# A change to a kernel

A Trainium2 kernel in Tile for eight cores. Each change is traced through the code before it is run; then its result is given, and at the end why.

## The inputs

From the reference program:

~~~python
D_MODEL = 1024
BATCH = 1
SEQ = 512
DEPTH = 2
HEAD_DIM = 64
SWA_HEADS = 6
SWA_KV_HEADS = 2
SWA_GROUP = SWA_HEADS // SWA_KV_HEADS
SWA_WINDOW = 128
DIL_WINDOWS = (128, 512, 2048)
DIL_RATES = (1, 4, 16)
DIL_GROUPS = 3
DIL_HEADS_PER_GROUP = 2
DIL_HEADS = DIL_GROUPS * DIL_HEADS_PER_GROUP
MEM_HEADS = 4
MEM_LEN = 256
N_BUCKETS = 32
MAX_DISTANCE = 2048
SELF_HEADS = SWA_HEADS + DIL_HEADS
FFN_DIM = 2816
BLOCK = 128
N_BRANCH = 3
N_SANDWICH = 6
EPS = 1e-6
A_Q = SWA_HEADS * HEAD_DIM
A_KV = SWA_KV_HEADS * HEAD_DIM
B_W = DIL_HEADS * HEAD_DIM
C_W = MEM_HEADS * HEAD_DIM
P_IN = A_Q + 2 * A_KV + 3 * B_W + C_W
kernel_name = "hybrid_swa_dilated_memory_macaron_block"
_drawn_inputs = setup_float32
def setup_float32(seed: int = 0) -> dict:
    key = jax.random.key(0)
    ks = jax.random.split(key, 20)
    f32 = jnp.float32
    def nrm(k, shape, fan_in):
        return jax.random.normal(k, shape, f32) * (fan_in ** -0.5)
    return {
        "x": jax.random.normal(ks[0], (BATCH, SEQ, D_MODEL), f32),
        "mem": jax.random.normal(ks[1], (BATCH, MEM_LEN, D_MODEL), f32),
        "rel_bias": 0.5 * jax.random.normal(ks[2], (N_BUCKETS, SELF_HEADS), f32),
        "norm_gain": 1.0 + 0.05 * jax.random.normal(ks[3], (DEPTH, N_SANDWICH, D_MODEL), f32),
        "mem_norm_gain": 1.0 + 0.05 * jax.random.normal(ks[4], (DEPTH, D_MODEL), f32),
        "w_ffn1_in": nrm(ks[5], (DEPTH, D_MODEL, 2 * FFN_DIM), D_MODEL),
        "w_ffn1_out": nrm(ks[6], (DEPTH, FFN_DIM, D_MODEL), FFN_DIM),
        "w_in": nrm(ks[7], (DEPTH, D_MODEL, P_IN), D_MODEL),
        "sinks": 0.5 * jax.random.normal(ks[8], (DEPTH, SWA_HEADS), f32),
        "w_mem_kv": nrm(ks[9], (DEPTH, D_MODEL, 2 * C_W), D_MODEL),
        "w_gate": nrm(ks[10], (DEPTH, D_MODEL, N_BRANCH * D_MODEL), D_MODEL),
        "b_gate": 0.01 * jax.random.normal(ks[11], (DEPTH, N_BRANCH, D_MODEL), f32),
        "w_br_a": nrm(ks[12], (DEPTH, A_Q, D_MODEL), A_Q),
        "w_br_b": nrm(ks[13], (DEPTH, B_W, D_MODEL), B_W),
        "w_br_c": nrm(ks[14], (DEPTH, C_W, D_MODEL), C_W),
        "w_o": nrm(ks[15], (DEPTH, D_MODEL, D_MODEL), D_MODEL),
        "w_ffn2_in": nrm(ks[16], (DEPTH, D_MODEL, 2 * FFN_DIM), D_MODEL),
        "w_ffn2_out": nrm(ks[17], (DEPTH, FFN_DIM, D_MODEL), FFN_DIM),
    }
def setup_float32(seed=0):
    import zlib
    import numpy as np
    out = dict(_drawn_inputs(seed))
    spreads = {}
    factors = {'sinks': 5.46, 'b_gate': 8.0}
    for name, (base, spread) in spreads.items():
        noise = np.random.default_rng([zlib.crc32(name.encode()), seed]).standard_normal(out[name].shape)
        drawn = base * np.exp(spread * noise) if base else spread * noise
        out[name] = __import__('jax').numpy.asarray(drawn.astype(out[name].dtype))
    for name, factor in factors.items():
        out[name] = (out[name] * factor).astype(out[name].dtype)
    return out
def setup_inputs():
    return {k: jnp.asarray(v).astype(jnp.bfloat16) for k, v in setup_float32(0).items()}
~~~

## The kernel

This version passes the check below. Parts that the changes do not touch are left out, as marked.

~~~python
import numpy as np
from contextlib import ExitStack
from concourse import mybir, bass
BF = mybir.dt.bfloat16
F32 = mybir.dt.float32
ALU = mybir.AluOpType
ACT = mybir.ActivationFunctionType
AX = mybir.AxisListType
EPS = 1e-6
NEG = -1e30
RG = [list(range(8))]
H = 352
MT = [(0, 128), (128, 128), (256, 96)]
DEPTH = 2
TOP, LEN = 511, 1024
def input_shard_spec():
    A = ("core_a", "core_b", "hbm")
    return {
        "w_ffn1_out": (None, A, None),
        "w_ffn2_out": (None, A, None),
        "w_gate": (None, None, A),
        "w_mem_kv": ("core_a", None, ("core_b", "hbm")),
        "mem_norm_gain": ("core_a", None),
    }
def _take(g, n):
    for _ in range(n):
        if next(g, 1) is not None:
            return
        yield
def _bucket(dist):
    max_exact = 16
    d = np.maximum(dist, 1).astype(np.float32)
    large = max_exact + (np.log(d / np.float32(max_exact)) / np.float32(np.log(2048 / max_exact))
                         * np.float32(16)).astype(np.int32)
    large = np.minimum(large, 31)
    return np.where(dist < max_exact, dist, large)
def _onehot(valid):
    oh = np.zeros((33, LEN), np.float32)
    for u in range(LEN):
        d = TOP - u
        if valid(d):
            oh[_bucket(np.array([d]))[0], u] = 1.0
        else:
            oh[32, u] = 1.0
    return oh
def _consts():
    import ml_dtypes
    bf = ml_dtypes.bfloat16
    oh = np.concatenate([
        _onehot(lambda d: 0 <= d <= 127),
        _onehot(lambda d: 0 <= d <= 128),
        _onehot(lambda d: d >= 0 and d % 4 == 0 and d <= 512),
        _onehot(lambda d: d >= 0 and d % 16 == 0 and d <= 2048),
    ], axis=1).astype(bf)
    idx = np.arange(128)
    ident = np.eye(128, dtype=np.float32)
    flip = np.zeros((128, 128), np.float32)
    flip[idx, (idx // 32) * 32 + 31 - idx % 32] = 1.0
    perm = np.zeros((128, 128), np.float32)
    perm[idx, (idx % 4) * 32 + idx // 4] = 1.0
    pair = (idx[:, None] % 32 == idx[None, :] % 32).astype(np.float32) / 1024
    pair0 = (idx[:, None] // 4 == idx[None, :] % 32).astype(np.float32) / 1024
    fold = (idx[:, None] // 64 * 32 + idx[:, None] % 32 == np.arange(64)[None, :]).astype(np.float32)
    blk = (idx[:, None] // 32 % 2 == idx[None, :] // 64).astype(np.float32)
    return oh, np.concatenate([ident, flip, perm, blk, fold], axis=1).astype(bf), np.concatenate([pair0, pair], axis=1)
def kernel(tc, ins, outs):
    nc = tc.nc
    out = outs[0]
    oh_np, id_np, pair_np = _consts()
    oh_d = nc.inline_tensor(oh_np, name="c_onehot")
    id_d = nc.inline_tensor(id_np, name="c_ident")
    pr_d = nc.inline_tensor(pair_np, name="c_pair")
    vec_d = nc.dram_tensor("bias_vecs", [12, LEN], BF)
    pid = nc.sync.partition_id()
    g3, g6 = (pid >= 3), (pid >= 6)
    o_q1 = 128 * pid - 64 * ((pid >= 1) + (pid >= 2)) + 384 * g3 + 768 * g6
    o_q2 = o_q1 + 192 - 128 * g3
    o_kv = 128 * pid + 384 + 512 * (pid >= 1) - 896 * (pid >= 4) + 768 * (pid >= 5)
    o_q1 = o_q1.with_bounds(min_val=0, max_val=1920)
    o_q2 = o_q2.with_bounds(min_val=64, max_val=1984)
    o_kv = o_kv.with_bounds(min_val=384, max_val=1664)
    DEP = mybir.DependencyInfo(mybir.DependencyClass.Sync, mybir.DependencyReason.DATA)
    with ExitStack() as es:
        cp = es.enter_context(tc.sbuf_pool(name="const", bufs=1))
        wp = es.enter_context(tc.sbuf_pool(name="wts", bufs=1))
        fw = es.enter_context(tc.sbuf_pool(name="ffnw", bufs=2))
        xp = es.enter_context(tc.sbuf_pool(name="xchg", bufs=1))
        wk = es.enter_context(tc.sbuf_pool(name="work", bufs=1))
        pp = es.enter_context(tc.psum_pool(name="mm", bufs=3))
        pt = es.enter_context(tc.psum_pool(name="tp", bufs=1))
        def mmt(h, shape=(128, 512), dt=F32):
            return pp.tile(list(shape), dt, name=f"mm{h}", tag=f"mm{h}")
        def tpt(h, shape, dt=BF):
            return pt.tile(list(shape), dt, name=f"tp{h}", tag=f"tp{h}")
        def wt(h, name, shape, dt, bufs=1):
            return wk.tile(list(shape), dt, name=f"{name}{h}", tag=f"{name}{h}", bufs=bufs)
        warm = cp.tile([128, 1], F32, name="warm")
        nc.vector.memset(warm[:], 0.0)
        nc.scalar.activation(warm[:], warm[:], ACT.Exp)
        x, xbs = [], []
        for h in range(2):
            xb = wt(h, "xb", (128, 256), BF)
            src = ins["x"][0, bass.ds(pid * 32 + 256 * h, 32), :].rearrange("t (f c) -> (t f) c", f=4)
            nc.sync.dma_start(out=xb[:], in_=src)
            xbs.append(xb)
            if h == 0:
                pairs = cp.tile([128, 256], F32, name="pairs")
                nc.sync.dma_start(out=pairs[:], in_=pr_d[:, :])
                idf = cp.tile([128, 576], BF, name="idf")
                nc.sync.dma_start(out=idf[:], in_=id_d[:, :])
        ident, flip, perm = idf[:, 0:128], idf[:, 128:256], idf[:, 256:384]
        blk, fold = idf[:, 384:512], idf[:, 512:576]
        pair0, pairm = pairs[:, 0:128], pairs[:, 128:256]
        grow = cp.tile([104, 128], BF, name="grow")
        nc.scalar.dma_start(out=grow[0:96, :], in_=ins["norm_gain"].rearrange("l i (k p) -> (l i k) p", p=128))
        nc.scalar.dma_start(out=grow[96:104, :], in_=ins["mem_norm_gain"].rearrange("l (k p) -> (l k) p", p=128))
        relb = cp.tile([33, 12], BF, name="relb")
        nc.vector.memset(relb[32:33, :], NEG)
        nc.scalar.dma_start(out=relb[0:32, :], in_=ins["rel_bias"][:, :])
        oht = wp.tile([33, 4 * LEN], BF, name="oht")
        nc.scalar.dma_start(out=oht[:], in_=oh_d[:, :])
        pending = []
        def pace(inst, n=1):
            for _ in range(n):
                if pending:
                    d = pending.pop(0)()
                    tc.add_manual_dep(d.ins, inst.ins.name, DEP, reason="pace weight loads")
        def queue_load(o, i):
            pending.append(lambda: nc.sync.dma_start(out=o, in_=i))
        def load_ffn(l, which):
            win, wout = ins[f"w_ffn{which}_in"], ins[f"w_ffn{which}_out"]
            wi = fw.tile([128, 8, 2, H], BF, name="wi", tag="wi")
            src = win[l].rearrange("(k p) (two n) -> p k two n", p=128, two=2)
            for k in [*range(0, 8, 2), *range(1, 8, 2)]:
                queue_load(wi[:, k], src[:, k, :, bass.ds(pid * H, H)])
            wo = fw.tile([128, 3, 1024], BF, name="wo", tag="wo")
            for m, (o, n) in enumerate(MT):
                queue_load(wo[0:n, m, :], wout[l, o:o + n, :])
            return wi, wo
        def load_in(l):
            src = ins["w_in"][l].rearrange("(k p) n -> p k n", p=128)
            tq = wp.tile([128, 8, 2, 64], BF, name="w_q", tag="w_q", bufs=2)
            tk = wp.tile([128, 8, 128], BF, name="w_kv", tag="w_kv", bufs=2)
            for k in range(0, 8, 4):
                queue_load(tk[:, k:k + 4], src[:, k:k + 4, bass.ds(o_kv, 128)])
            for k in range(0, 8, 4):
                for a, o in enumerate((o_q1, o_q2)):
                    queue_load(tq[:, k:k + 4, a], src[:, k:k + 4, bass.ds(o, 64)])
            g = wp.tile([128, 8, 384], BF, name="w_g", tag="w_g", bufs=2)
            src = ins["w_gate"][l].rearrange("(k p) n -> p k n", p=128)
            for k in range(0, 8, 2):
                queue_load(g[:, k:k + 2], src[:, k:k + 2])
            return tk, tq, g
        def load_out(l):
            br = wp.tile([128, 8, 1024], BF, name="w_br", tag="w_br")
            for hh in range(2):
                queue_load(br[64 * hh:64 * hh + 64, 0:3, :],
                           ins["w_br_a"][l, 192 * hh:192 * hh + 192, :].rearrange("(i d) n -> d i n", d=64))
            b = ins["w_br_b"][l].rearrange("(k p) n -> p k n", p=128)
            for k in range(3):
                queue_load(br[:, 3 + k, :], b[:, k])
            b = ins["w_br_c"][l].rearrange("(k p) n -> p k n", p=128)
            for k in range(2):
                queue_load(br[:, 6 + k, :], b[:, k])
            o = wp.tile([128, 8, 1024], BF, name="w_o", tag="w_o")
            src = ins["w_o"][l].rearrange("(k p) n -> p k n", p=128)
            for k in range(8):
                queue_load(o[:, k], src[:, k])
            return br, o
        ffn_w = load_ffn(0, 1)
        while pending:
            pending.pop(0)()
        ones128 = cp.tile([128, 128], BF, name="ones128")
        nc.gpsimd.memset(ones128[:], 1.0)
        mhalf = cp.tile([128, 1], F32, name="mhalf")
        nc.gpsimd.memset(mhalf[:], -0.5)
        evec = cp.tile([128, 8], F32, name="evec")
        nc.gpsimd.memset(evec[:], 0.0)
        for j, e in ((0, 4 * EPS), (3, EPS), (4, EPS), (7, EPS)):
            nc.gpsimd.memset(evec[:, j:j + 1], e)
        s3 = [cp.tile([128, 1], F32, name=f"s3{h}") for h in range(2)]
        Qbs = []
        for h in range(2):
            Qb = cp.tile([128, 8, 2, 32], BF, name=f"Qb{h}")
            nc.gpsimd.memset(Qb[:], 0.0)
            Qbs.append(Qb)
        for h in range(2):
            t = cp.tile([128, 256], F32, name=f"x{h}")
            px = mmt(h, (128, 256))
            nc.tensor.matmul(px[:], lhsT=perm, rhs=xbs[h][:], start=True, stop=True)
            nc.vector.tensor_copy(t[:], px[:])
            x.append(t)
        gps = tpt(1, (128, 104))
        nc.tensor.transpose(gps[:], grow[:], ident[0:104, 0:104])
        gT = cp.tile([128, 104], F32, name="gT")
        nc.vector.tensor_copy(gT[:], gps[:])
        behind = {}
        res_last = [None]
        def after(what, inst):
            d = behind.pop(what, None)
            if d is not None:
                tc.add_manual_dep(inst.ins, d.ins.name,
                                  mybir.DependencyInfo(mybir.DependencyClass.NoSync, mybir.DependencyReason.DATA),
                                  reason="issue order")
        def square_of(src, h):
            with tc.high_priority():
                junk = wt(h, "junk", (128, 256), BF)
                ss = wt(h, "ss", (128, 1), F32)
                nc.scalar.activation(junk[:], src, ACT.Square, accum_out=ss[:])
            return ss
        def rstd_of(ss, eps, h, pairm=pairm):
            with tc.high_priority():
                p = tpt(h, (128, 1), F32)
                nc.tensor.matmul(p[:], lhsT=pairm, rhs=ss[:], start=True, stop=True)
                v = wt(h, "var", (128, 1), F32)
                nc.vector.tensor_scalar_add(v[:], p[:], eps)
                r = wt(h, "rstd", (128, 1), F32)
                nc.gpsimd.tensor_tensor(out=r[:], in0=v[:], in1=mhalf[:], op=ALU.pow)
            return r
        def scaled(r, h):
            with tc.high_priority():
                xn = wt(h, "xn", (128, 256), BF)
                after("xn", nc.vector.tensor_scalar_mul(xn[:], x[h][:], r))
            return xn
        def send_h(xn, l, i, h):
            hgs = []
            hT = wt(h, "hT", (128, 2, 4, 32), BF)
            c0 = (l * 6 + i) * 8
            with tc.high_priority():
                tp = tpt(h, (128, 2, 128))
                for j in range(2):
                    nc.tensor.transpose(tp[:, j, :], xn[:, 128 * j:128 * j + 128], ident)
                for j in range(2):
                    i_ = nc.vector.tensor_tensor(
                        out=hT[:, j], in0=tp[:, j].rearrange("p (f t) -> p f t", f=4),
                        in1=gT[:, c0:c0 + 8].rearrange("p (f j) -> p j f", f=4)[:, j].unsqueeze(2).to_broadcast([128, 4, 32]),
                        op=ALU.mult)
                    after("hT", i_)
            for j in range(2):
                hg = xp.tile([128, 8, 4, 32], BF, name=f"hg{h}{j}", tag=f"hg{h}{j}")
                exchange([(hg[:], hT[:, j], "repeat", "R p k t -> S p R k t")], 2 * h + j)
                hgs.append(hg)
            return [hgs[k % 2][:, :, k // 2, :] for k in range(8)]
        def exchange(pairs, stream):
            with tc.collective(replica_groups=RG, shared_outs=[p[0] for p in pairs], sems=1, stream=stream) as cc:
                (s,) = cc.sems
                inc = 0
                for (dst, src, kind, pat) in pairs:
                    inc += cc.remote_dma_broadcast_einops(dst, src, remote_sem=s, sizes={"j": 8} if "(j p)" in pat else None, **{kind: pat})
                cc.wait_inc(s, inc, acquire=[p[0] for p in pairs])
        def ffn_in(hg, wts, h, res):
            wi, wo = wts
            hid = wt(h, "hid", (128, 3, 256), BF)
            res["hid"] = hid
            def proj(dst, two, m, ks, first=True):
                o, n = MT[m]
                for k in ks:
                    last = nc.tensor.matmul(dst[0:n], lhsT=wi[:, k, two, o:o + n], rhs=hg[k],
                                            start=(first and k == 0), stop=(k == 7), skip_group_check=True)
                return last
            def glu_a(t, pa):
                with tc.high_priority():
                    nc.scalar.activation(t, pa, ACT.Tanh, scale=0.5)
                    nc.vector.scalar_tensor_tensor(out=t, in0=t, scalar=1.0, in1=pa, op0=ALU.add, op1=ALU.mult)
            def glu_b(t, pb, o):
                with tc.high_priority():
                    nc.vector.tensor_tensor(out=o, in0=t, in1=pb, op=ALU.mult)
            EV, OD = range(0, 8, 2), range(1, 8, 2)
            pa, pb = mmt(h), mmt(h)
            t = wt(h, "glu", (128, 512), F32)
            for p, two in ((pa, 0), (pb, 1)):
                for m in range(2):
                    last = proj(p[:, 256 * m:256 * m + 256], two, m, EV, m == 0)
                pace(last)
                yield
            for p, two in ((pa, 0), (pb, 1)):
                for m in range(2):
                    last = proj(p[:, 256 * m:256 * m + 256], two, m, OD)
                pace(last)
                if two == 0:
                    glu_a(t[:], pa[:])
                else:
                    glu_b(t[:], pb[:], hid[:, 0:2, :].rearrange("p m t -> p (m t)"))
                yield
            pa2, pb2 = mmt(h, (128, 256)), mmt(h, (128, 256))
            t2 = wt(h, "pn", (128, 256), F32)
            pace(proj(pa2, 0, 2, [*EV, *OD]))
            glu_a(t2[0:96], pa2[0:96])
            yield
            pace(proj(pb2, 1, 2, [*EV, *OD]))
            glu_b(t2[0:96], pb2[0:96], hid[0:96, 2, :])
            yield
        def ffn_out(res, wts, h):
            wi, wo = wts
            hid = res["hid"]
            part = xp.tile([128, 2, 8, 128], BF, name=f"part{h}", tag=f"part{h}")
            res["recv"] = []
            def mms(po, c, sg, ms):
                for m in ms:
                    o, n = MT[m]
                    for s in range(4):
                        t0 = 32 * (4 * sg + s)
                        for f in range(4):
                            last = nc.tensor.matmul(po[32 * f:32 * f + 32, s, :], lhsT=hid[0:n, m, t0:t0 + 32],
                                                    rhs=wo[0:n, m, 256 * f + 128 * c:256 * f + 128 * c + 128],
                                                    start=(m == 0 and s == 0), stop=(m == 2),
                                                    tile_position=(0, 32 * f), skip_group_check=True)
                return last
            def done(po, c, sg):
                if sg and c:
                    nc.vector.tensor_copy(part[:, c, 4 * sg:4 * sg + 4, :], po[:])
                else:
                    nc.scalar.copy(part[:, c, 4 * sg:4 * sg + 4, :], po[:])
            def send(c):
                recv = xp.tile([128, 8, 128], BF, name=f"recv{h}{c}", tag=f"recv{h}{c}")
                exchange([(recv[:], part[:, c], "rearrange", "R p S c -> S p R c")], 2 * h + c)
                res["recv"].append(recv)
            pos = [mmt(h, (128, 4, 128)) for _ in range(2)]
            for sg in range(2):
                mms(pos[sg], 0, sg, (0, 1))
                yield
            for sg in range(2):
                last = mms(pos[sg], 0, sg, (2,))
                done(pos[sg], 0, sg)
            pace(last)
            send(0)
            yield
            for sg in range(2):
                po = mmt(h, (128, 4, 128))
                last = mms(po, 1, sg, (0, 1, 2))
                done(po, 1, sg)
                if sg == 0:
                    yield
            pace(last)
            send(1)
            yield
        def stats(y, c0, n, l, ii, coef, nxt, h, res):
            if c0 == 0:
                res["yg"] = wt(h, "pn", (128, 256), F32)
                res["st"] = []
            yg = res["yg"][:, c0:c0 + n]
            st = wt(h, f"st{len(res['st'])}", (128, 3), F32)
            res["st"].append(st)
            with tc.high_priority():
                j1 = wt(h, "junk", (128, 256), BF)
                nc.vector.scalar_tensor_tensor(out=yg, in0=y, scalar=coef, in1=gB[:, l, ii, c0:c0 + n], op0=ALU.mult, op1=ALU.mult)
                nc.scalar.activation(j1[:, 0:n], y, ACT.Square, accum_out=st[:, 0:1])
                if nxt is not None:
                    j2 = wt(h, "xn", (128, 256), BF)
                    nc.scalar.activation(j1[:, 0:n], yg, ACT.Square, accum_out=st[:, 2:3])
                    nc.vector.scalar_tensor_tensor(out=j2[:, 0:n], in0=x[h][:, c0:c0 + n], scalar=2.0, in1=yg,
                                                   op0=ALU.mult, op1=ALU.mult, accum_out=st[:, 1:2])
        def norms(ev, nxt, h, res):
            sts = res["st"]
            with tc.high_priority():
                p = tpt(h, (128, 4), F32)
                if nxt is None:
                    for j, st in enumerate(sts):
                        nc.tensor.matmul(p[:, 0:1], lhsT=pairm, rhs=st[:, 0:1], start=(j == 0), stop=(j == len(sts) - 1))
                else:
                    nc.tensor.matmul(p[:, 3:4], lhsT=pairm, rhs=s3[h][:], start=True, stop=True, skip_group_check=True)
                    for j, st in enumerate(sts):
                        nc.tensor.matmul(p[:, 0:3], lhsT=pairm, rhs=st[:], start=False, stop=(j == len(sts) - 1), skip_group_check=True)
                n = 1 if nxt is None else 4
                v = wt(h, "var", (128, 4), F32)
                nc.vector.tensor_tensor(out=v[:, 0:n], in0=p[:, 0:n], in1=ev[:, 0:n], op=ALU.add)
                r = wt(h, "rstd", (128, 3), F32)
                nc.gpsimd.tensor_tensor(out=r[:, 0:1], in0=v[:, 0:1], in1=mhalf[:], op=ALU.pow)
                if nxt is None:
                    xo = res["xo"] = wt(h, "xn", (128, 256), BF)
                    nc.vector.scalar_tensor_tensor(out=xo[:], in0=res["yg"][:], scalar=r[:, 0:1], in1=x[h][:], op0=ALU.mult, op1=ALU.add)
                    return
                nc.vector.scalar_tensor_tensor(out=r[:, 1:2], in0=v[:, 2:3], scalar=r[:, 0:1], in1=v[:, 1:2], op0=ALU.mult, op1=ALU.add)
                nc.vector.scalar_tensor_tensor(out=r[:, 1:2], in0=r[:, 1:2], scalar=r[:, 0:1], in1=v[:, 3:4], op0=ALU.mult, op1=ALU.add)
                nc.vector.tensor_scalar_max(r[:, 1:2], r[:, 1:2], EPS)
                nc.gpsimd.tensor_tensor(out=r[:, 2:3], in0=r[:, 1:2], in1=mhalf[:], op=ALU.pow)
# ... lines 377 to 382 left out
            yield
        def sum_x2(h):
            j = wt(h, "junk", (128, 256), BF)
            nc.scalar.activation(j[:], x[h][:], ACT.Square, accum_out=s3[h][:])
        def ffn_post(res, l, which, h, nxt):
            ii = 0 if which == 1 else 2
            for c in range(2):
                y = tpt(h, (128, 128), F32) if c == 0 else mmt(h, (128, 128))
                for r in range(8):
                    last = nc.tensor.matmul(y[:], lhsT=ident, rhs=res["recv"][c][:, r, :], start=(r == 0), stop=(r == 7), skip_group_check=True)
                res_last[0] = last
                stats(y[:], 128 * c, 128, l, ii, 0.5, nxt, h, res)
                yield
            yield from norms(evec[:, 0:4], nxt, h, res)
        bias = []
        def prep_bias_vecs():
            for ty, (h0, h1) in enumerate(((0, 6), (6, 8), (8, 10), (10, 12))):
                n = h1 - h0
                vs = wt(0, "bv", (6, LEN), BF, bufs=3)
                for c in range(0, LEN, 512):
                    pv = mmt(1)
                    nc.tensor.matmul(pv[0:n, :], lhsT=relb[:, h0:h1], rhs=oht[:, ty * LEN + c:ty * LEN + c + 512],
                                     start=True, stop=True)
                    nc.scalar.copy(vs[0:n, c:c + 512], pv[0:n, :])
                nc.sync.dma_start(out=vec_d[h0:h1, :], in_=vs[0:n, :])
                yield
        def prep_bias():
            for h in range(2):
                nk = 256 * (h + 1)
                b = cp.tile([128, 3, nk], BF, name=f"bias{h}")
                for part_, (r0, hs, step_) in enumerate(((0, 3, 1), (6, 1, 2))):
                    for a in range(2):
                        base = vec_d[r0 + hs * a, bass.ds(TOP - 31 - 256 * h - pid * 32, nk)]
                        src = bass.AP(base.tensor, base.offset, [[1, 32], [step_ * LEN, 3], [1, nk]])
                        o0 = 64 * part_ + 32 * a
                        nc.sync.dma_start(out=b[o0:o0 + 32, :, :], in_=src)
                bias.append(b)
        memkv = cp.tile([128, 8, 256], BF, name="memkv")
        vcs = []
        def prep_mem():
            scr = wp.tile([128, 7168], BF, name="scr2")
            memT = scr[:, 0:2048].rearrange("p (k m) -> p k m", k=8)
            mkv = scr[:, 2048:3072].rearrange("p (k n) -> p k n", k=8)
            mbs = [scr[:, 3072 + 1024 * mt:4096 + 1024 * mt] for mt in range(2)]
            for mt in range(2):
                nc.sync.dma_start(out=mbs[mt], in_=ins["mem"][0, 128 * mt:128 * mt + 128, :])
            nc.sync.dma_start(out=mkv, in_=ins["w_mem_kv"][0].rearrange("(k p) n -> p k n", p=128))
            yield
            mns = []
            for mt in range(2):
                mn = scr[:, 5120 + 1024 * mt:6144 + 1024 * mt]
                ss = wt(mt, "mss", (128, 1), F32)
                tc.keep_in_program_order(nc.scalar.activation(mn, mbs[mt], ACT.Square, accum_out=ss[:]))
                r = wt(mt, "mr", (128, 1), F32)
                tc.keep_in_program_order(nc.vector.tensor_scalar(out=r[:], in0=ss[:], scalar1=1.0 / 1024, scalar2=EPS,
                                                                 op0=ALU.mult, op1=ALU.add))
                nc.gpsimd.tensor_tensor(out=r[:], in0=r[:], in1=mhalf[:], op=ALU.pow)
                nc.vector.tensor_scalar_mul(mn, mbs[mt], r[:])
                mns.append(mn)
                yield
            for mt in range(2):
                for hf in range(2):
                    tp = tpt(1, (128, 4, 128))
                    for j in range(4):
                        k = 4 * hf + j
                        nc.tensor.transpose(tp[:, j, :], mns[mt][:, 128 * k:128 * k + 128], ident)
                    nc.vector.tensor_tensor(
                        out=memT[:, 4 * hf:4 * hf + 4, 128 * mt:128 * mt + 128], in0=tp[:],
                        in1=gT[:, 96 + 4 * hf:100 + 4 * hf].unsqueeze(2).to_broadcast([128, 4, 128]), op=ALU.mult)
                    yield
            pk = mmt(0, (128, 256))
            for k in range(8):
                nc.tensor.matmul(pk[:], lhsT=mkv[:, k, :], rhs=memT[:, k, :], start=(k == 0), stop=(k == 7))
            ms = wt(1, "ms", (128, 256), BF)
            nc.scalar.copy(ms[:], pk[:])
            exchange([(memkv[:], ms[:], "repeat", "R p c -> S p R c")], 4)
            yield
            for l in range(2):
                vc = cp.tile([128, 2, 256], BF, name=f"vc{l}")
                tp = mmt(1, (128, 2, 256), BF)
                for mt in range(2):
                    for v in range(2):
                        nc.tensor.transpose(tp[:, mt, 128 * v:128 * v + 128], memkv[:, 4 * l + 2 + v, 128 * mt:128 * mt + 128], ident)
                nc.vector.tensor_copy(vc[:], tp[:])
                vcs.append(vc)
                yield
        gB = cp.tile([128, 2, 3, 256], BF, name="gB")
        brow = cp.tile([6, 128], BF, name="brow")
        nsink = cp.tile([64, 6], F32, name="nsink")
        bT = cp.tile([128, 6], F32, name="bT")
        snk = cp.tile([64, 6], BF, name="snk")
        def prep_small():
            ng = ins["norm_gain"]
            for f in range(4):
                base = ng[0, 1, 256 * f:256 * f + 256]
                src = bass.AP(base.tensor, base.offset, [[0, 32], [2048, 6], [1, 256]])
                nc.sync.dma_start(out=gB[32 * f:32 * f + 32].rearrange("p l i c -> p (l i) c"), in_=src)
            for l in range(2):
                nc.sync.dma_start(out=brow[3 * l:3 * l + 3, :],
                                  in_=ins["b_gate"][l].rearrange("i (k p) -> (i k) p", p=128)[bass.ds(pid * 3, 3), :])
            for hh in range(2):
                base = ins["sinks"][0, 3 * hh:3 * hh + 3]
                nc.sync.dma_start(out=snk[32 * hh:32 * hh + 32, :].rearrange("p (l i) -> p l i", l=2),
                                  in_=bass.AP(base.tensor, base.offset, [[0, 32], [6, 2], [1, 3]]))
        def prep_bT():
            tc.keep_in_program_order(nc.vector.tensor_scalar_mul(nsink[:], snk[:], -1.0))
            bps = tpt(1, (128, 6))
            nc.tensor.transpose(bps[:], brow[:], ident[0:6, 0:6])
            nc.vector.tensor_scalar_mul(bT[:], bps[:], 0.5)
        KV = xp.tile([128, 2, 8, 256], BF, name="KV")
        Vt = xp.tile([128, 2, 2, 4, 128], BF, name="Vt")
        def mix_kvq(s, h, w_kv, w_q):
            hg = s["hg"]
            kvp, qp = mmt(h, (128, 256)), mmt(h, (128, 256))
            EV, OD = range(0, 8, 2), range(1, 8, 2)
            def kv(ks_):
                for k in ks_:
                    last = nc.tensor.matmul(kvp[:], lhsT=w_kv[:, k, :], rhs=hg[k], start=(k == 0), stop=(k == 7))
                return last
            def q(ks_):
                for k in ks_:
                    last = nc.tensor.matmul(qp[:], lhsT=w_q[:, k].rearrange("p a c -> p (a c)"), rhs=hg[k],
                                            start=(k == 0), stop=(k == 7))
                return last
# ... lines 507 to 519 left out
        def mix_gates(s, l, h, w_g):
# ... lines 521 to 534 left out
            gr = xp.tile([128, 8, 96], BF, name=f"gr{h}", tag=f"gr{h}")
# ... lines 536 to 538 left out
        def attention(s, l, h):
# ... lines 540 to 546 left out
            D = wt(h, "D", (128, 4, 128), BF)
            PAIRS = [((i, 0), (3 + i, 1 + i)) for i in range(3)]
# ... lines 549 to 577 left out
            lo, hi = slice(0, 64), slice(64, 128)
            with tc.high_priority():
                nc.vector.tensor_reduce(mj[hi, 0:1], negm[hi, 0:3], axis=AX.X, op=ALU.min)
                nc.vector.tensor_tensor(out=nm[:], in0=negm[lo, 0:3], in1=ns, op=ALU.min)
                nc.vector.tensor_scalar(out=fe[hi], in0=negm[hi, 0:3].unsqueeze(1).to_broadcast([64, 2, 3]), scalar1=-1.0,
                                        scalar2=mj[hi, 0:1], op0=ALU.mult, op1=ALU.add)
                nc.vector.tensor_tensor(out=fe[lo, 0, :], in0=nm[:], in1=negm[lo, 0:3], op=ALU.subtract)
                d0 = nc.vector.tensor_tensor(out=fe[lo, 1, :], in0=nm[:], in1=ns, op=ALU.subtract)
                nc.scalar.activation(fe[:], fe[:], ACT.Exp)
                nc.vector.tensor_tensor(out=wd[:], in0=dn[:, 0:3], in1=fe[:, 0, :], op=ALU.mult)
                nc.vector.tensor_tensor(out=wd[lo], in0=wd[lo], in1=fe[lo, 1, :], op=ALU.add)
                nc.vector.tensor_reduce(mj[hi, 1:2], wd[hi], axis=AX.X, op=ALU.add)
                nc.vector.reciprocal(wd[lo], wd[lo])
                nc.vector.reciprocal(mj[hi, 1:2], mj[hi, 1:2])
                nc.vector.tensor_tensor(out=r4[lo, 0:3], in0=wd[lo], in1=fe[lo, 0, :], op=ALU.mult)
                d1 = nc.vector.tensor_scalar_mul(r4[hi, 0:3], fe[hi, 0, :], mj[hi, 1:2])
                ds = [nc.vector.tensor_scalar_mul(D[:, i, :], ident, r4[:, i:i + 1]) for i in range(3)]
                behind["xn"], behind["hT"] = (d0, d1)[h], ds[0]
            nc.vector.reciprocal(r4[:, 3:4], dn[:, 3:4])
            nc.vector.tensor_scalar_mul(D[:, 3, :], ident, r4[:, 3:4])
            yield
            vps = tpt(h, (128, 8, 128))
            for t2 in range(2):
                for v in range(4):
                    last = nc.tensor.transpose(vps[:, 4 * t2 + v, :], KV[:, h, 4 + v, 128 * t2:128 * t2 + 128], ident)
            pace(last)
            tc.keep_in_program_order(nc.scalar.copy(Vt[:, h].rearrange("p a v c -> p (a v c)"), vps[:].rearrange("p v c -> p (v c)")))
            yield
            def flipped(P, i, n, on_act):
                ps = mmt(h, (128, n, 128))
                for t in range(n):
                    last = nc.tensor.matmul(ps[:, t, :], lhsT=P[:, 128 * t:128 * t + 128], rhs=D[:, i, :], start=True, stop=True,
                                            skip_group_check=True)
                pace(last)
                PT = wt(h, "PT", (128, 4, 128), BF, bufs=3)
                if on_act:
                    nc.scalar.copy(PT[:, 0:n, :], ps[:])
                else:
                    nc.vector.tensor_copy(PT[:, 0:n, :], ps[:])
                return PT
            def pv(pr, v_of, PT, c0, n):
                for hh in range(2):
                    for t in range(n):
                        nc.tensor.matmul(od[64 * hh:64 * hh + 64, 32 * pr:32 * pr + 32], lhsT=v_of(t)[:, 64 * hh:64 * hh + 64],
                                         rhs=PT[:, t, c0 + 32 * hh:c0 + 32 * hh + 32], start=(t == 0), stop=(t == n - 1),
                                         tile_position=(0, 64 * hh), skip_group_check=True)
            def weighted(i, PT):
                pv(i, lambda t: Vt[:, t // 2, t % 2, 0, :], PT, 0, nt)
                pv(3 + i, lambda t: Vt[:, t // 2, t % 2, 1 + i, :], PT, 64, nt)
            PTm = flipped(Pm[:], 3, 2, True)
            yield
            PT0 = flipped(Ps[0], 0, nt, True)
            yield
            PT1 = flipped(Ps[1], 1, nt, False)
            yield
            od = tpt(h, (128, 256), F32)
            for p_ in range(2):
                pv(6 + p_, lambda t: vcs[l][:, t, 128 * p_:128 * p_ + 128], PTm, 64 * p_, 2)
            PT2 = flipped(Ps[2], 2, nt, True)
            weighted(0, PT0)
            yield
# ... lines 639 to 645 left out
        def mix_merge(s, l, h, wts):
# ... lines 647 to 652 left out
            for b, (k0, k1) in enumerate(((0, 3), (3, 6), (6, 8))):
                bp = mmt(h, (128, 256))
                for t in range(8):
                    for k in range(k0, k1):
                        last = nc.tensor.matmul(bp[:, 32 * t:32 * t + 32], lhsT=br[:, k, 128 * t:128 * t + 128], rhs=oT[:, k, :],
                                                start=(k == k0), stop=(k == k1 - 1), skip_group_check=True)
                pace(last)
                nc.vector.tensor_tensor(out=acc[b], in0=g[:, 256 * b:256 * b + 256], in1=bp[:], op=ALU.mult)
                if b == 1:
                    nc.vector.tensor_tensor(out=acc[0], in0=acc[0], in1=acc[1], op=ALU.add)
                if b < 2:
                    yield
            mg = wt(h, "mg", (128, 256), BF)
            nc.vector.tensor_tensor(out=mg[:], in0=acc[0], in1=acc[2], op=ALU.add)
            yield
            y = mmt(h, (128, 256))
            for k in range(8):
                for f in range(4):
                    last = nc.tensor.matmul(y[32 * f:32 * f + 32, :], lhsT=mg[:, 32 * k:32 * k + 32], rhs=wo[:, k, 256 * f:256 * f + 256],
                                            start=(k == 0), stop=(k == 7), tile_position=(0, 32 * f), skip_group_check=True)
            pace(last)
            stats(y[:], 0, 256, l, 1, 1.0, (l, 4), h, s)
            yield
            yield from norms(evec[:, 4:8], (l, 4), h, s)
        def step(g, n=1):
            for _ in range(n):
                if next(g, 1) is not None:
                    return
        def drain(*gs):
            for g in gs:
                for _ in g:
                    pass
        def weave(pattern, **gs):
            for c in pattern:
                next(gs[c], None)
            drain(*gs.values())
        def flush(left=0):
            while len(pending) > left:
                pending.pop(0)()
        def store(h, behind_=None):
            xo = st[h]["xo"]
            xg = xp.tile([128, 8, 256], BF, name=f"xg{h}", tag=f"part{h}")
            o = out[0, 256 * h:256 * h + 256, :].rearrange("(r t) c -> t r c", r=8)
            for j in range(2):
                exchange([(xg[64 * j:64 * j + 64], xo[64 * j:64 * j + 64], "repeat", "R p c -> S p R c")], 2 * h + j)
            yield
            for f in range(4):
                eng = nc.scalar if f % 2 else nc.sync
                d = eng.dma_start(out=o[:, :, 256 * f:256 * f + 256], in_=xg[32 * f:32 * f + 32])
                if h == 0:
                    tc.add_manual_dep(d.ins, res_last[0].ins.name, DEP, reason="behind the other half's exchange")
        A, B = dict(), dict()
        st = (A, B)
        es.enter_context(tc.manual_schedule(engines={mybir.EngineType.PE}))
        bvec = prep_bias_vecs()
        rs = [rstd_of(square_of(xbs[h][:], h), EPS, h, pair0) for h in range(2)]
        xn = scaled(rs[0][:], 0)
        next(bvec)
        A["hg"] = send_h(xn, 0, 0, 0)
        next(bvec)
        xn = scaled(rs[1][:], 1)
        B["hg"] = send_h(xn, 0, 0, 1)
        drain(bvec)
        for h in range(2):
            sum_x2(h)
        prep_small()
        mem = prep_mem()
        next(mem)
        w_kv, w_q, w_g = load_in(0)
        flush()
        postB = iter(())
        for l in range(DEPTH):
            fA = ffn_in(A["hg"], ffn_w, 0, A)
            weave("fffppfpffopoooo", f=fA, p=postB, o=ffn_out(A, ffn_w, 0))
            fB = ffn_in(B["hg"], ffn_w, 1, B)
            pA = ffn_post(A, l, 1, 0, (l, 2))
            oB = ffn_out(B, ffn_w, 1)
            if l == 0:
                prep_bias()
                weave("mmfmfmfmfmppfpmfoopooo", f=fB, m=_take(mem, 7), p=pA, o=oB)
                prep_bT()
                w_out = load_out(0)
            else:
                weave("ffffppfpfoopooo", f=fB, p=pA, o=oB)
            flush(15)
            ffn_w2 = load_ffn(l, 2)
            pB = ffn_post(B, l, 1, 1, (l, 2))
            aA = attention(A, l, 0)
            weave("kkppgpgaaapaga", k=mix_kvq(A, 0, w_kv, w_q), p=pB, g=mix_gates(A, l, 0, w_g), a=_take(aA, 5))
            weave("mamamaaakak", a=aA, k=mix_kvq(B, 1, w_kv, w_q), m=mem)
            flush(11)
            mA = mix_merge(A, l, 0, w_out)
            weave("mmmgmaamaggmaaaaaa", g=mix_gates(B, l, 1, w_g), m=mA, a=attention(B, l, 1))
            flush()
            if l + 1 < DEPTH:
                nxt = load_ffn(l + 1, 1)
                w_kv, w_q, w_g = load_in(l + 1)
            weave("ffmmmfmfmffomoooo", f=ffn_in(A["hg"], ffn_w2, 0, A), m=mix_merge(B, l, 1, w_out), o=ffn_out(A, ffn_w2, 0))
            if l + 1 < DEPTH:
                w_out = load_out(l + 1)
            fB = ffn_in(B["hg"], ffn_w2, 1, B)
            last_l = l + 1 == DEPTH
            pA = ffn_post(A, l, 2, 0, None if last_l else (l + 1, 0))
            oB = ffn_out(B, ffn_w2, 1)
            weave("ffffppfpfoopooo", f=fB, p=pA, o=oB)
            postB = ffn_post(B, l, 2, 1, None if last_l else (l + 1, 0))
            if last_l:
                sA = store(0)
                next(sA)
                for _ in range(2):
                    next(postB)
                drain(sA)
                drain(postB)
                drain(store(1))
            else:
                flush(25)
                ffn_w = nxt
~~~

## The check

Each version is built for the chip and then run in the instruction-level simulator with its race detector on. The run must end, and the outputs must be finite and agree with the reference within bounds. A version can fail by a data race, a semaphore race, a deadlock, NaN or inf, wrong values, a read of memory that it has not written, or a refusal by the build. The simulator fills memory that was never written with NaN and refuses most reads of bytes that still belong to an earlier tile. Tile gives a tile its slot at its first write; tiles of one tag take their slots in the order in which the code first writes them, while other ready work may be reordered; a deadlock over slots is found when the kernel is built.

## Change 1, to the kernel above

~~~diff
--- before.py
+++ after.py
@@ -71,14 +71,6 @@
     id_d = nc.inline_tensor(id_np, name="c_ident")
     pr_d = nc.inline_tensor(pair_np, name="c_pair")
     vec_d = nc.dram_tensor("bias_vecs", [12, LEN], BF)
-    pid = nc.sync.partition_id()
-    g3, g6 = (pid >= 3), (pid >= 6)
-    o_q1 = 128 * pid - 64 * ((pid >= 1) + (pid >= 2)) + 384 * g3 + 768 * g6
-    o_q2 = o_q1 + 192 - 128 * g3
-    o_kv = 128 * pid + 384 + 512 * (pid >= 1) - 896 * (pid >= 4) + 768 * (pid >= 5)
-    o_q1 = o_q1.with_bounds(min_val=0, max_val=1920)
-    o_q2 = o_q2.with_bounds(min_val=64, max_val=1984)
-    o_kv = o_kv.with_bounds(min_val=384, max_val=1664)
     DEP = mybir.DependencyInfo(mybir.DependencyClass.Sync, mybir.DependencyReason.DATA)
     with ExitStack() as es:
         cp = es.enter_context(tc.sbuf_pool(name="const", bufs=1))
@@ -98,22 +90,35 @@
         nc.vector.memset(warm[:], 0.0)
         nc.scalar.activation(warm[:], warm[:], ACT.Exp)
         x, xbs = [], []
-        for h in range(2):
-            xb = wt(h, "xb", (128, 256), BF)
-            src = ins["x"][0, bass.ds(pid * 32 + 256 * h, 32), :].rearrange("t (f c) -> (t f) c", f=4)
-            nc.sync.dma_start(out=xb[:], in_=src)
-            xbs.append(xb)
-            if h == 0:
-                pairs = cp.tile([128, 256], F32, name="pairs")
-                nc.sync.dma_start(out=pairs[:], in_=pr_d[:, :])
-                idf = cp.tile([128, 576], BF, name="idf")
-                nc.sync.dma_start(out=idf[:], in_=id_d[:, :])
+        xin = wp.tile([128, 8, 1024], BF, name="xin", tag="w_br")
+        def load_x(h):
+            for t in (2 * h, 2 * h + 1):
+                nc.sync.dma_start(out=xin[:, t], in_=ins["x"][0, 128 * t:128 * t + 128, :])
+        load_x(0)
+        pid = nc.sync.partition_id()
+        g3, g6 = (pid >= 3), (pid >= 6)
+        o_q1 = 128 * pid - 64 * ((pid >= 1) + (pid >= 2)) + 384 * g3 + 768 * g6
+        o_q2 = o_q1 + 192 - 128 * g3
+        o_kv = 128 * pid + 384 + 512 * (pid >= 1) - 896 * (pid >= 4) + 768 * (pid >= 5)
+        o_q1 = o_q1.with_bounds(min_val=0, max_val=1920)
+        o_q2 = o_q2.with_bounds(min_val=64, max_val=1984)
+        o_kv = o_kv.with_bounds(min_val=384, max_val=1664)
+        pairs = cp.tile([128, 128], F32, name="pairs")
+        idf = cp.tile([128, 576], BF, name="idf")
+        def load_rows():
+            for h in range(2):
+                xb = wt(h, "xb", (128, 256), BF)
+                nc.sync.dma_start(out=xb[:], in_=ins["x"][0, bass.ds(pid * 32 + 256 * h, 32), :].rearrange("t (f c) -> (t f) c", f=4))
+                xbs.append(xb)
+            nc.sync.dma_start(out=pairs[:], in_=pr_d[:, 128:256])
+            load_x(1)
         ident, flip, perm = idf[:, 0:128], idf[:, 128:256], idf[:, 256:384]
         blk, fold = idf[:, 384:512], idf[:, 512:576]
-        pair0, pairm = pairs[:, 0:128], pairs[:, 128:256]
+        pairm = pairs[:, :]
         grow = cp.tile([104, 128], BF, name="grow")
         nc.scalar.dma_start(out=grow[0:96, :], in_=ins["norm_gain"].rearrange("l i (k p) -> (l i k) p", p=128))
         nc.scalar.dma_start(out=grow[96:104, :], in_=ins["mem_norm_gain"].rearrange("l (k p) -> (l k) p", p=128))
+        nc.scalar.dma_start(out=idf[:], in_=id_d[:, :])
         relb = cp.tile([33, 12], BF, name="relb")
         nc.vector.memset(relb[32:33, :], NEG)
         nc.scalar.dma_start(out=relb[0:32, :], in_=ins["rel_bias"][:, :])
@@ -168,6 +173,9 @@
                 queue_load(o[:, k], src[:, k])
             return br, o
         ffn_w = load_ffn(0, 1)
+        for _ in range(8):
+            pending.pop(0)()
+        load_rows()
         while pending:
             pending.pop(0)()
         ones128 = cp.tile([128, 128], BF, name="ones128")
@@ -184,12 +192,6 @@
             Qb = cp.tile([128, 8, 2, 32], BF, name=f"Qb{h}")
             nc.gpsimd.memset(Qb[:], 0.0)
             Qbs.append(Qb)
-        for h in range(2):
-            t = cp.tile([128, 256], F32, name=f"x{h}")
-            px = mmt(h, (128, 256))
-            nc.tensor.matmul(px[:], lhsT=perm, rhs=xbs[h][:], start=True, stop=True)
-            nc.vector.tensor_copy(t[:], px[:])
-            x.append(t)
         gps = tpt(1, (128, 104))
         nc.tensor.transpose(gps[:], grow[:], ident[0:104, 0:104])
         gT = cp.tile([128, 104], F32, name="gT")
@@ -202,21 +204,6 @@
                 tc.add_manual_dep(inst.ins, d.ins.name,
                                   mybir.DependencyInfo(mybir.DependencyClass.NoSync, mybir.DependencyReason.DATA),
                                   reason="issue order")
-        def square_of(src, h):
-            with tc.high_priority():
-                junk = wt(h, "junk", (128, 256), BF)
-                ss = wt(h, "ss", (128, 1), F32)
-                nc.scalar.activation(junk[:], src, ACT.Square, accum_out=ss[:])
-            return ss
-        def rstd_of(ss, eps, h, pairm=pairm):
-            with tc.high_priority():
-                p = tpt(h, (128, 1), F32)
-                nc.tensor.matmul(p[:], lhsT=pairm, rhs=ss[:], start=True, stop=True)
-                v = wt(h, "var", (128, 1), F32)
-                nc.vector.tensor_scalar_add(v[:], p[:], eps)
-                r = wt(h, "rstd", (128, 1), F32)
-                nc.gpsimd.tensor_tensor(out=r[:], in0=v[:], in1=mhalf[:], op=ALU.pow)
-            return r
         def scaled(r, h):
             with tc.high_priority():
                 xn = wt(h, "xn", (128, 256), BF)
@@ -248,6 +235,48 @@
                 for (dst, src, kind, pat) in pairs:
                     inc += cc.remote_dma_broadcast_einops(dst, src, remote_sem=s, sizes={"j": 8} if "(j p)" in pat else None, **{kind: pat})
                 cc.wait_inc(s, inc, acquire=[p[0] for p in pairs])
+        def first_h(h, res):
+            with tc.high_priority() if h == 0 else ExitStack():
+                X = [xin[:, 2 * h + t, :] for t in range(2)]
+                ss = wt(h, "ss2", (128, 2), F32)
+                j0, j1 = [wt(0, "bv", (128, LEN), BF, bufs=3) for _ in range(2)]
+                nc.scalar.activation(j0[:], X[0], ACT.Square, accum_out=ss[:, 0:1])
+                nc.vector.scalar_tensor_tensor(out=j1[:], in0=X[1], scalar=1.0, in1=X[1], op0=ALU.mult, op1=ALU.mult,
+                                               accum_out=ss[:, 1:2])
+                r = wt(h, "ssr", (128, 2), F32)
+                nc.vector.tensor_scalar(out=r[:], in0=ss[:], scalar1=1.0 / 1024, scalar2=EPS, op0=ALU.mult, op1=ALU.add)
+                nc.gpsimd.tensor_tensor(out=r[:], in0=r[:], in1=mhalf[:].to_broadcast([128, 2]), op=ALU.pow)
+                for t in range(2):
+                    nc.vector.tensor_scalar_mul(X[t], X[t], r[:, t:t + 1])
+            yield
+            hgs = []
+            for j in range(2):
+                with tc.high_priority() if h == 0 else ExitStack():
+                    ps = tpt(h, (128, 4, 256)) if j == 0 else mmt(1, (128, 4, 256), BF)
+                    for t in range(2):
+                        for kk in range(4):
+                            k = 2 * kk + j
+                            nc.tensor.transpose(ps[:, kk, 128 * t:128 * t + 128], X[t][:, 128 * k:128 * k + 128], ident)
+                    hg = xp.tile([128, 8, 4, 32], BF, name=f"hg{h}{j}", tag=f"hg{h}{j}")
+                    for kk in range(4):
+                        o, i = hg[:, :, kk, :], ps[:, kk, :].rearrange("p (r t) -> p r t", r=8)
+                        if kk < 2:
+                            nc.vector.tensor_scalar_mul(o, i, gT[:, 2 * kk + j:2 * kk + j + 1])
+                        else:
+                            nc.scalar.activation(o, i, ACT.Copy, scale=gT[:, 2 * kk + j:2 * kk + j + 1])
+                    hgs.append(hg)
+                if h or j:
+                    res["hg"] = [hgs[k % 2][:, :, k // 2, :] for k in range(8)] if j else None
+                yield
+        def rows():
+            for h in range(2):
+                t = cp.tile([128, 256], F32, name=f"x{h}")
+                px = mmt(1, (128, 256))
+                nc.tensor.matmul(px[:], lhsT=perm, rhs=xbs[h][:], start=True, stop=True)
+                nc.vector.tensor_copy(t[:], px[:])
+                x.append(t)
+                sum_x2(h)
+            yield
         def ffn_in(hg, wts, h, res):
             wi, wo = wts
             hid = wt(h, "hid", (128, 3, 256), BF)
@@ -697,7 +726,7 @@
                 exchange([(xg[64 * j:64 * j + 64], xo[64 * j:64 * j + 64], "repeat", "R p c -> S p R c")], 2 * h + j)
             yield
             for f in range(4):
-                eng = nc.scalar if f % 2 else nc.sync
+                eng = nc.scalar if f % 2 and h else nc.sync
                 d = eng.dma_start(out=o[:, :, 256 * f:256 * f + 256], in_=xg[32 * f:32 * f + 32])
                 if h == 0:
                     tc.add_manual_dep(d.ins, res_last[0].ins.name, DEP, reason="behind the other half's exchange")
@@ -705,16 +734,11 @@
         st = (A, B)
         es.enter_context(tc.manual_schedule(engines={mybir.EngineType.PE}))
         bvec = prep_bias_vecs()
-        rs = [rstd_of(square_of(xbs[h][:], h), EPS, h, pair0) for h in range(2)]
-        xn = scaled(rs[0][:], 0)
+        fh = [first_h(h, (A, B)[h]) for h in range(2)]
+        next(fh[0])
         next(bvec)
-        A["hg"] = send_h(xn, 0, 0, 0)
-        next(bvec)
-        xn = scaled(rs[1][:], 1)
-        B["hg"] = send_h(xn, 0, 0, 1)
-        drain(bvec)
-        for h in range(2):
-            sum_x2(h)
+        drain(fh[0])
+        next(fh[1])
         prep_small()
         mem = prep_mem()
         next(mem)
@@ -723,7 +747,10 @@
         postB = iter(())
         for l in range(DEPTH):
             fA = ffn_in(A["hg"], ffn_w, 0, A)
-            weave("fffppfpffopoooo", f=fA, p=postB, o=ffn_out(A, ffn_w, 0))
+            if l == 0:
+                weave("fvfvftvtfrfooooo", f=fA, v=bvec, t=fh[1], r=rows(), o=ffn_out(A, ffn_w, 0))
+            else:
+                weave("fffppfpffopoooo", f=fA, p=postB, o=ffn_out(A, ffn_w, 0))
             fB = ffn_in(B["hg"], ffn_w, 1, B)
             pA = ffn_post(A, l, 1, 0, (l, 2))
             oB = ffn_out(B, ffn_w, 1)
~~~

### Trace

1. Hunks in the diff's order.
- `pid`, `o_q1`, `o_q2`, `o_kv` move after the first loads.
- `xin` `[128, 8, 1024]` takes tag `w_br`. `load_x` fills chunks 2h and 2h+1. `pairs` shrinks to `[128, 128]`. `load_rows` loads `xb`, `pairs` and the second half of x.
- The `idf` load moves to the scalar queue.
- Eight weight loads run, then `load_rows()`, then the rest.
- The early build of `x[h]` goes, as do `square_of` and `rstd_of`.
- New `first_h` uses tags `ss2`, `ssr`, `bv0`, `tp{h}`, `mm1`, `hg{h}{j}`. New `rows` uses `x{h}`, `mm1`, `junk`, `s3`.
- `store` sends all of half 0 on the sync queue.
- The opening replaces `scaled`/`send_h`/`sum_x2` by the `fh` generators, and the first weave of layer 0 becomes `"fvfvftvtfrfooooo"`.

2. Moved registers. `load_x(0)` uses only constant indices, 128*t for t = 0, 1. The first use of `pid` is in `load_ffn`, called after the definition. Closed by the position of `ffn_w = load_ffn(0, 1)`.

3. `xin` and tag `w_br`. The tile has the same size as `w_br`, with one slot. Chunks 0 and 1 are written by `load_x(0)`, 2 and 3 by `load_x(1)`; `first_h` reads `2 * h + t`, so 0..3 only. Could `w_br` be loaded over it too early? `load_out(0)` is called after both first weaves of layer 0, and `fh[1]` is drained in the first of them. Tile orders the slot change behind the last transpose.

4. `pairs`. Columns 128:256 of `pr_d` are the old `pairm`, and `pairm = pairs[:, :]` matches. `pair0` had one printed user, the removed `rstd_of` call. `load_rows()` writes `pairs` before any printed `norms`.

5. Index check of `first_h`. Feature chunk k = 2*kk + j goes to `hg[:, :, kk, :]`; the reader takes `hgs[k % 2][:, :, k // 2, :]`. For k = 5: j = 1, kk = 2, agreeing. Token columns 128*t + i split as `(r t)` with r = 8 give token 32*r + t, which is the order that the old gather produced. The gain column 2*kk + j is layer 0, norm 0 of `gT`. `ps` is 4*256*2 = 2048 bytes, one bank; the bf16 transposes write even, aligned unit-step runs, so the Trainium skill's PSUM page on paired 2-byte transposes is met.

6. Operands. The in-place scale of `X[t]` follows `r`, which follows both sums, so the squares have read `X` before it is overwritten. `pow` runs on SBUF operands on GpSimd. Both PSUM readers are VectorE and ScalarE, which may read bf16 there. ScalarE and VectorE read the same `ps` bank; Tile serializes a same-bank pair of two engines.

7. Slots of `bv0`, three buffers: first writes run j0, j1, vs0, then `fh[1]`'s j0, j1, then vs1, vs2, vs3. Could the second j0, j1 wait on PE work behind them? They depend on `xin` loads, on releases of the first j0, j1 and on the tag's order behind vs0, whose PE work comes ahead of them, so vs1 follows without a cycle. Tag `mm1`: pv, pv, ps fill three slots, each evacuated by ScalarE or VectorE; no cycle appears.

8. `rows` appends `x[0]`, `x[1]` and fills `s3` inside the first weave, ahead of `ffn_post` in the second. `B["hg"]` is set by the second `t`, before `fB`. `A["hg"]` is set by `drain(fh[0])`. `bvec` is advanced once outside and three times inside, four types in all, before `prep_bias` reads `vec_d`.

9. The `hg` tiles are now first written locally; later ones arrive by `exchange` with `shared_outs`, whose slot follows the local readers. `hg` of the first phase therefore needs no peer.

10. The new weave pattern, run by hand. How many steps does `ffn_in` have? The first loop over `((pa, 0), (pb, 1))` yields 2, the second 2, then one after `glu_a(t2[0:96], pa2[0:96])` and one after `glu_b(t2[0:96], pb2[0:96], hid[0:96, 2, :])`: six. The old string `"fffppfpffopoooo"` has f at positions 0, 1, 2, 5, 7, 8: six, all before the first `o`. The new string `f v f v f t v t f r f o o o o o` has f at 0, 2, 4, 8, 10: five.

11. What does the fifth `f` leave undone? Calls 1 and 2 do the even chunks, calls 3 and 4 the odd chunks with `hid[:, 0:2, :]` written in call 4. Call 5 projects `pa2` and runs `glu_a`. Call 6, `pace(proj(pb2, 1, 2, [*EV, *OD]))` and the write of `hid[0:96, 2, :]`, has not run when the `o` steps begin. It runs only in `drain(*gs.values())`, after all five `o`.

12. Do the `o` steps read that part? Steps one and two call `mms(pos[sg], 0, sg, (0, 1))`, harmless. Step three calls `mms(pos[sg], 0, sg, (2,))`, with `o, n = MT[2] = (256, 96)` and `lhsT=hid[0:96, 2, t0:t0 + 32]`. Steps four and five use `(0, 1, 2)` for the second column half. All read `hid[0:96, 2, :]` before any instruction in program order has written it.

13. Can anything reorder the write ahead? Tile takes dependencies from program order, so the late `glu_b` is a write after these reads and waits for them. PE is also under `manual_schedule`, so `pb2`'s matmuls stay behind. Does an earlier tile of tag `hid0` supply the bytes? This is layer 0's first `ffn_in` for half 0, the first tile of that tag in the printed code. The bytes were never written, so the stationary operand is the NaN fill, and all of `part0` would carry it to every core.

14. Remaining: `store`'s queue choice changes only the issuer, with the manual dependency kept for h = 0. Space: `xin` and `bv0` add nothing, `pairs` frees 512 bytes, the new `ss2` and `ssr` are tiny. Left out parts of `norms`, `attention` and the mix functions do not bear on the finding.

15. Weighing. The one fault is certain on every schedule and sits in the first feed-forward of layer 0: five `f` where six steps are needed. It should show as a read of never-written `hid[0:96, 2, :]`; the same bytes surfacing as NaN is the second way it could be named. No deadlock or race precedes it in the printed lines.

Verdict before the run: it reads memory that it has not written, or goes out of bounds (chance of passing: 3 in 100).

### Result

The version read memory that it had not written, or went out of bounds.

~~~text
concourse.bass_interp.WorkerFailure: Worker process crashed during simulation: 1 (exit code 1), 2 (exit code 1), 3 (exit code 1), 4 (exit code 1), 5 (exit code 1), 6 (exit code 1), 7 (exit code 1), 8 (exit code 1)
Worker 1 raised RuntimeError: Attempt to read data for sbuf tensor hid0_265 (id: 48) accessed memory that's uninitialized
(The other workers' errors are in this exception's `raised`, and on stderr.)
~~~

## Trying a fix

Steps 10 to 12 found it. The message's `hid0_265` is the `hid` tile of tag `hid0`; `hid[0:96, 2, :]` is read by the third `o`, while the sixth `f` runs only in the drain. The listed workers 1 to 8 share this program. The new pattern string needs one more `f`.

~~~diff
--- before.py
+++ after.py
@@ -749,5 +749,5 @@
             fA = ffn_in(A["hg"], ffn_w, 0, A)
             if l == 0:
-                weave("fvfvftvtfrfooooo", f=fA, v=bvec, t=fh[1], r=rows(), o=ffn_out(A, ffn_w, 0))
+                weave("fvfvftvtfrffooooo", f=fA, v=bvec, t=fh[1], r=rows(), o=ffn_out(A, ffn_w, 0))
             else:
                 weave("fffppfpffopoooo", f=fA, p=postB, o=ffn_out(A, ffn_w, 0))
~~~

All six steps of `ffn_in` now precede the five `o`, so `glu_b` writes `hid[0:96, 2, :]` before its first read. `pb2` is the fourth tile of `mm0` in that generator, and it waits for `pa`, whose reader `glu_a` depends on nothing later. The other strings have six `f` before the third `o`. The remaining risk is a second fault hidden behind this early crash, in the new opening or in the slots of `bv0` and `mm1`. Chance of passing: 87 in 100.

The patched version passed the check.

The pass confirms that the sixth `f`, placed before the `o` steps, closes the read in the simulator; the patched version was not run on a chip. It cures the fault and takes back no part of the change. The first two `o` read chunks 0 and 1 alone, so by the code the added letter could also stand between the second and third `o`; that was not run. The hunks of the change passed together, and none was tested alone.

## Why change 1 failed

The rule comes from the code of `weave`: a generator advances only by its letters, and what remains runs in `drain(*gs.values())`. Tile takes dependencies from program order, so a write left for that drain is ordered after the reads, not before them. Before the change, the string `"fffppfpffopoooo"` served layer 0 as well and carried the write ahead of its readers.

On a chip (not run), the matmuls would take whatever SBUF held there, so layer 0's first feed-forward would be wrong. That follows from the code.

The trace in hindsight. The forecast before the run of change 1 was right. Steps 10 to 12 decided it, and their counts hold on recounting. The result settles step 15's doubt between a refused read and NaN: the read was refused. The pass of the patched version shows that the other hunks listed in step 1, taken together, do not fail the check. No deciding step rested on left-out lines.

To carry over. When a string that interleaves generators is rewritten, count each generator's yields against its letters, and see which writes are left for the closing drain while a consumer in the same string already reads them.
